# A change to a kernel

A Trainium2 kernel in raw Bass. Each change is traced through the code before it is run; then its result is given, and at the end why.

## The inputs

From the reference program:

~~~python
D_MODEL = 1024
BATCH = 1
SEQ = 512
DEPTH = 2
N_META = 16
HG_HEADS = 8
HG_KDIM = 128
HG_VDIM = 128
HG_WIDTH = HG_HEADS * HG_VDIM
HG_QK_WIDTH = HG_HEADS * HG_KDIM
CHUNK = 16
AT_HEADS = 8
AT_HEAD_DIM = 64
AT_WIDTH = AT_HEADS * 2 * AT_HEAD_DIM
MIX_WIDTH = HG_WIDTH + AT_WIDTH
Q_BLOCK = 128
ROPE_THETA = 10000.0
NORM_EPS = 1e-6
F_FLOOR = 1e-30
IN_COLS = (HG_QK_WIDTH, HG_QK_WIDTH, HG_QK_WIDTH, HG_WIDTH, HG_WIDTH,
           AT_WIDTH, AT_WIDTH, AT_WIDTH, AT_WIDTH)
IN_WIDTH = 9216
kernel_name = "hymba_hgrn2_diffattn_encoder"
_drawn_inputs = setup_inputs
def setup_inputs(seed: int = 0) -> dict:
    key = jax.random.key(seed)
    ks = jax.random.split(key, 10)
    f32 = jnp.float32
    return {
        "x": jax.random.normal(ks[0], (BATCH, SEQ, D_MODEL), f32),
        "meta_tokens": jax.random.normal(ks[1], (N_META, D_MODEL), f32),
        "norm_g": 1.0 + 0.02 * jax.random.normal(ks[2], (DEPTH, D_MODEL), f32),
        "w_in": jax.random.normal(ks[3], (DEPTH, D_MODEL, IN_WIDTH), f32) * D_MODEL ** -0.5,
        "hg_lb_logits": jax.random.normal(ks[4], (DEPTH, 2, HG_QK_WIDTH), f32),
        "hg_norm_g": 1.0 + 0.02 * jax.random.normal(ks[5], (DEPTH, HG_VDIM), f32),
        "diff_lambda": 0.1 * jax.random.normal(ks[6], (DEPTH, 4, AT_HEAD_DIM), f32),
        "diff_subln_g": 1.0 + 0.02 * jax.random.normal(ks[7], (DEPTH, 2 * AT_HEAD_DIM), f32),
        "w_out": jax.random.normal(ks[8], (DEPTH, MIX_WIDTH, D_MODEL), f32) * MIX_WIDTH ** -0.5,
        "final_norm_g": 1.0 + 0.02 * jax.random.normal(ks[9], (D_MODEL,), f32),
    }
def setup_inputs(seed=0):
    import zlib
    import numpy as np
    out = dict(_drawn_inputs(seed))
    spreads = {}
    factors = {'hg_norm_g': 4.737, 'diff_subln_g': 6.23, 'final_norm_g': 2.855}
    for name, (base, spread) in spreads.items():
        noise = np.random.default_rng([zlib.crc32(name.encode()), seed]).standard_normal(out[name].shape)
        drawn = base * np.exp(spread * noise) if base else spread * noise
        out[name] = jnp.asarray(drawn.astype(out[name].dtype))
    for name, factor in factors.items():
        out[name] = (out[name] * factor).astype(out[name].dtype)
    return out
~~~

## The kernel

This version passes the check below. Parts that the changes do not touch are left out, as marked.

~~~python
import math
from contextlib import ExitStack
import concourse.bass as bass
import numpy as np
from concourse import mybir
P = 128
DEPTH = 2
D_MODEL = 1024
N_META = 16
SEQ = 512
T = N_META + SEQ
HALF = T // 2
HG_HEADS = 8
AT_HEADS = 8
AT_HEAD_DIM = 64
HEADS = HG_HEADS + AT_HEADS
KT = D_MODEL // P
# ... lines 18 to 21 left out
ROPE_THETA = 10000.0
N_CHUNKS = SEQ // P
LEVELS = 8
# ... lines 25 to 27 left out
LAST = DEPTH - 1
# ... lines 29 to 31 left out
TOTALS_AT = {}
# ... lines 33 to 36 left out
TOTALS = _at
EARLY_TILES = 4
EARLY_K = KT - 1
# ... lines 40 to 49 left out
UNITS = layer_units()
LAYER_UNITS = len(UNITS)
FIRST_UNIT = {c: next(i for i, u in enumerate(UNITS) if u[1] == c and u[0] != "outA") for c in range(HEADS)}
OUT_A_END = max(i for i, u in enumerate(UNITS) if u[0] == "outA") + 1
OUT_B = UNITS.index(("outB", HEADS, 0, HEADS - 1))
OUT_LATE = OUT_B + EARLY_TILES
# ... lines 56 to 60 left out
TURN_KEYS = LEVELS + 1
HG_STEPS = LEVELS + 5
KF, KB, QB, QF = range(4)
TURNS = LEVELS - 1
PRODUCTS = LEVELS - 2
NEAR_STEP = 5
COPIES = LEVELS - 2
# ... lines 68 to 86 stand in the diff
def fed_units(c):
    fed = [i for i, u in enumerate(UNITS) if u[3] == c]
# ... lines 89 to 91 left out
def fed_pieces(c):
    first, end = fed_units(c)
    pieces = [(i, k) for i in range(first, end) for k in range(pieces_per_unit(c))]
    if c == HEADS - 1:
        late = EARLY_K - 1
        two_units = [p for p in pieces if p[0] < first + 2]
        pieces = [p for p in two_units if p[1] < late] + [p for p in two_units if p[1] == late] + \
            pieces[len(two_units):]
    return pieces
def pieces_by(c, s):
    if s < 0:
        return 0
    first, last = fed_units(c)
    pieces = (last - first) * pieces_per_unit(c)
    return round(share_fed(c, s) * pieces)
def units_after(c, s):
    earlier, now = pieces_by(c, s - 2), pieces_by(c, s - 1)
    last = {i: at for at, (i, _) in enumerate(fed_pieces(c))}
    return [i for i, at in last.items() if earlier <= at < now]
def unit_of(tile):
    return next(i for i, u in enumerate(UNITS) if u[0] == "outB" and u[2] == tile)
def short(l, what):
    return l == LAST and what in REAL_ONLY
def query_chunks(l):
    return N_CHUNKS + (l < LAST)
def before(a, full, per):
    return full * min(a, LAST * per) + (full - 1) * max(a - LAST * per, 0)
def turned(n):
    return before(n, 2, HEADS)
def gated_by(l, what, c):
    at = l * (3 * HG_HEADS + AT_HEADS)
# ... lines 123 to 137 left out
    for i, at in sorted(LANDED.items()):
        while at in taken:
# ... lines 140 to 144 left out
def late_by(c, s, steps):
    return [i for i in LANDED if LANDED[i] + steps.get(UNITS[i][0], steps["any"]) == HG_STEPS * c + s]
def units_taken(c, s):
    return late_by(c, s, {"av": 0 if c == HG_HEADS else 1, "any": 0})
def units_gated(c, s):
    return [i for i in late_by(c, s, {"any": 1}) if UNITS[i][0] in ("zf", "zb", "g", "ag")]
def units_raised(c, s):
    return [i for i in RAISED if RAISED[i] == HG_STEPS * c + s]
def units_cut(c, s):
# ... lines 154 to 162 stand in the diff
                  level_masks, identity, rope, out_t):
    f32 = mybir.dt.float32
# ... lines 165 to 170 left out
    N_CUT = 3
    ctx = ExitStack()
# ... lines 173 to 178 stand in the diff
        u_hi = sb("u_hi", [P, KT, T], f32r)
        u_lo = sb("u_lo", [P, KT, T], f32r)
# ... lines 181 to 186 left out
        ident = sb("ident", [P, P])
# ... lines 188 to 197 left out
        lam = sb("lam", [P, DEPTH])
        stage = sb("stage", [P, 2, 2, T])
# ... lines 200 to 205 stand in the diff
        q_raw = qk_dec[:, 1, 0, :]
        k_sum = qk_dec[:, 1, 1, :]
        k_level = qk_dec[:, 0, :, :]
        parity = sb("parity", [P, 2, P], f32r)
        q_level = sb("q_level", [P, 2, T])
        q_stack = sb("q_stack", [P, 2, T], f32r)
        k_stack = sb("k_stack", [P, 2, T], f32r)
        k_low = sb("k_low", [P, 2, T], f32r)
# ... lines 214 to 226 stand in the diff
        o_sums = sb("o_sums", [P, N_CHUNKS + 1])
        o_inv = sb("o_inv", [P, N_CHUNKS + 1])
# ... lines 229 to 232 left out
        sq = mixed_t
        rms_inv = sb("rms_inv", [P, T])
# ... lines 235 to 242 stand in the diff
        main, meta = far[:, 0, :], far[:, 1, :]
        consts_in = sem("consts_in")
# ... lines 245 to 251 left out
        pads_set = sem("pads_set")
# ... lines 253 to 270 left out
        v_turned = sem("v_turned")
        v_ready = sem("v_ready")
# ... lines 273 to 277 left out
        sq_ready = sem("sq_ready")
        o_taken = sem("o_taken")
        o_inv_ready = sem("o_inv_ready")
        o_scaled = sem("o_scaled")
        o_turned = sem("o_turned")
        pool_step = sem("pool_step")
        root_ready = sem("root_ready")
        mixed = sem("mixed")
        mix_hi_ready = sem("mix_hi_ready")
        mix_lo_ready = sem("mix_lo_ready")
        s_done = sem("s_done")
        max_ready = sem("max_ready")
# ... lines 290 to 296 stand in the diff
        h_sq_added = sem("h_sq_added")
        h_sq_summed = sem("h_sq_summed")
# ... lines 299 to 318 left out
        stack_hi = sem("stack_hi")
        stack_lo = sem("stack_lo")
# ... lines 321 to 323 left out
        act_step = sem("act_step")
# ... lines 325 to 337 left out
        comps = (slice(0, AT_HEAD_DIM), slice(AT_HEAD_DIM, P))
        both = slice(0, HALF)
        def chunk(c):
            return slice(N_META + c * P, N_META + (c + 1) * P)
# ... lines 342 to 345 left out
        def last_out(l, j):
# ... lines 347 to 352 stand in the diff
            first = 0 if m < N_META else N_META
            return x[:, :, first:T].rearrange("p a (b h m) -> p a b h m", h=2, m=m)[:, :, :, half, :]
        def block_totals(a, m, half):
            n = (T if m <= N_META else SEQ) // m
# ... lines 357 to 410 left out
        def _(sp):
            def stack_other(a):
# ... lines 413 to 417 left out
                for comp, rows in enumerate(comps):
                    sp.dma_start(k_stack[comps[1 - comp], comp, :].bitcast(f32),
                                 k_stack[rows, comp, :].bitcast(f32)).then_inc(stacked, 16)
# ... lines 421 to 448 left out
        def _(pool):
            pool.memset(ones[:, :], 1.0).then_inc(ones_set, 1)
            pool.memset(eps_count[:, :], D_MODEL * NORM_EPS).then_inc(ones_set, 1)
            pool.memset(o_sums[:, :], 0.0).then_inc(ones_set, 1)
            pool.memset(minus_half[:, :], -0.5).then_inc(ones_set, 1)
            pool.memset(v_meta[:, :], 0.0).then_inc(pads_set, 1)
            pool.memset(score_meta[:, :], 0.0).then_inc(pads_set, 1)
# ... lines 456 to 461 stand in the diff
                if n > 0:
                    pool.wait_ge(o_scaled, n)
                pool.tensor_scalar(o_inv[:, :], o_sums[:, :], P * NORM_EPS, None, ALU.add)\
# ... lines 465 to 468 left out
            def cut_mixed(n):
                pool.wait_ge(mix_hi_ready, n + 1)
                ts = tokens(n // HEADS, "outA")
# ... lines 472 to 482 stand in the diff
        def _(act):
            own = [0]
            first_squares = [0]
            def step(ins):
                own[0] += 1
                ins.then_inc(act_step, 1)
                return own[0]
# ... lines 490 to 555 left out
            def gate(l, i):
# ... lines 557 to 560 left out
                if what in ("zf", "zb"):
# ... lines 562 to 568 left out
                    act.wait_ge(act_step, w)
                    act.activation(a, a, ACT.Identity, scale=one_minus_lb[:, l, row:row + 1],
                                   bias=lb[:, l, row:row + 1]).then_inc(gated, 1)
                    act.activation(ops[:, c % 2, (KF, KB)[d], :], b, ACT.Copy,
                                   scale=one_minus_lb[:, l, row:row + 1]).then_inc(k_scaled, 1)
                elif what in ("g", "ag"):
# ... lines 575 to 577 left out
                    else:
                        act.activation(a, b, ACT.Tanh, scale=0.5).then_inc(gated, 1)
            def copy_v(n):
# ... lines 581 to 586 stand in the diff
                for j in range(chunks):
                    rows = P if j < N_CHUNKS else N_META
                    ins = act.activation(o_rows[0:rows, j, :], o_rows[0:rows, j, :], ACT.Copy,
                                         scale=o_inv[0:rows, j:j + 1])
                    if j < chunks - 1:
                        step(ins)
                    else:
                        ins.then_inc(o_scaled, 1)
            def copy_first_level(g):
# ... lines 596 to 598 left out
                act.activation(score[:, :, :], pair[:, 0, :].rearrange("p (c n) -> p c n", c=N_CHUNKS),
                               ACT.Copy).then_inc(level_read, 1)
            def raise_dots(g):
                act.wait_ge(dots_ready, 2 * (g + 1))
                act.activation(dots_hi[:, :, :], dots, ACT.Copy).then_inc(dots_raised, 1)
            def copy_keys(g, c, lv):
# ... lines 605 to 610 left out
                act.activation(dst, halves_of(c, KF, m, first, T - first), ACT.Copy).then_inc(k_copied, 1)
            def copy_queries(g, c, lv):
# ... lines 613 to 618 left out
                act.activation(dst, halves_of(c, QB, m, first, T - first), ACT.Copy).then_inc(q_copied, 1)
            def hgrn(l, c, s):
# ... lines 621 to 630 left out
                if s == TURN_KEYS:
                    copy_v(n)
                    act.wait_ge(k_turned, 2 * g + 1)
                    act.activation(cols[:, 0:4, :], pair[:, 0, :].rearrange("p (c n) -> p c n", c=4),
                                   ACT.Copy).then_inc(k_ready, 1)
# ... lines 636 to 641 left out
                if s == HG_STEPS - 1:
                    if n > 0:
                        act.wait_ge(o_turned, turned(n))
                    act.wait_ge(o_done, g + 1)
                    chunks = query_chunks(l)
# ... lines 647 to 651 left out
                    ins.then_inc(o_taken, 1)
                    act.wait_ge(o_taken, n + 1)
                    for j in range(chunks):
                        rows = P if j < N_CHUNKS else N_META
                        ins = act.activation(cols[0:rows, j, :], o_rows[0:rows, j, :], ACT.Square,
                                             accum_out=o_sums[0:rows, j:j + 1])
                        if j < chunks - 1:
# ... lines 659 to 678 stand in the diff
                        act.wait_ge(p_ready, chunks_before + i - 1)
# ... lines 680 to 712 stand in the diff
                    act.activation((q_stack, k_stack)[i][rows, comp, :], gate_f[rows, i, :], ACT.Copy)\
                        .then_inc(stack_hi, 1)
            def round_mixed(l, c):
# ... lines 716 to 718 left out
                act.wait_ge(mixed, n + 1)
# ... lines 720 to 726 stand in the diff
                if k == 0:
# ... lines 728 to 734 left out
            for l in range(DEPTH):
# ... lines 736 to 748 left out
                for c in range(HEADS):
                    for s in range(steps_of(c)):
# ... lines 751 to 760 left out
                        for i in units_raised(c, s):
# ... lines 762 to 767 stand in the diff
                k = 0
                for i in range(OUT_LATE, LAYER_UNITS):
# ... lines 770 to 794 left out
        def _(dve):
            own = [0]
            def step(ins):
                own[0] += 1
                ins.then_inc(dve_step, 1)
                return own[0]
# ... lines 801 to 977 left out
            def finish_turn(l, i):
# ... lines 979 to 984 left out
                after(w)
# ... lines 986 to 998 stand in the diff
                dve.wait_ge(level_read, products_done(g, lv - 1))
# ... lines 1000 to 1101 left out
            def scale_output(n):
                dve.wait_ge(o_inv_ready, n + 1)
                rows = o_rows[:, 0:N_CHUNKS, :]
                ins = dve.tensor_tensor(rows, rows, o_inv[:, 0:N_CHUNKS].unsqueeze(2)
                                        .to_broadcast([P, N_CHUNKS, P]), ALU.mult)
                if n // HEADS < LAST:
                    step(ins)
                    rows = o_rows[0:N_META, N_CHUNKS, :]
                    ins = dve.tensor_scalar(rows, rows, o_inv[0:N_META, N_CHUNKS:N_CHUNKS + 1], None, ALU.mult)
                ins.then_inc(o_scaled, 1)
            def gate_main(l, c):
                n = l * HEADS + c
                gain = g_hg[:, l:l + 1] if c < HG_HEADS else g_at[:, l:l + 1]
                dve.wait_ge(o_turned, turned(n) + 1)
                dve.wait_ge(stage_read, 3 * n + 3)
                if n > 0:
                    dve.wait_ge(mix_lo_ready, n)
                ins = dve.scalar_tensor_tensor(mixed_t[:, N_META:T], main[:, :], gain,
                                               gates[:, c % 2, N_META:T], ALU.mult, ALU.mult)
                if l < LAST:
                    step(ins)
                else:
                    ins.then_inc(mixed, 1)
            def gate_meta(l, c):
                if l == LAST:
                    return
                gain = g_hg[:, l:l + 1] if c < HG_HEADS else g_at[:, l:l + 1]
                dve.wait_ge(o_turned, turned(l * HEADS + c) + 2)
                dve.scalar_tensor_tensor(mixed_t[:, 0:N_META], meta[:, 0:N_META], gain,
                                         gates[:, c % 2, 0:N_META], ALU.mult, ALU.mult).then_inc(mixed, 1)
# ... lines 1132 to 1166 left out
            def row_max(a, i, comp):
                rows = P if i < 4 else N_META
                dve.wait_ge(s_done, 2 * before(a, 5, AT_HEADS) + 2 * i + comp + 1)
                dve.tensor_reduce(neg_max[0:rows, i % 2, comp:comp + 1], pair[0:rows, :, both],
                                  axis=mybir.AxisListType.XY, op=ALU.max, negate=True)\
                    .then_inc(max_ready, 1)
            def attend(l, c, s):
# ... lines 1174 to 1201 stand in the diff
                cut_u_low(0, k)
                if k == 0:
# ... lines 1204 to 1210 left out
            for l in range(DEPTH):
# ... lines 1212 to 1223 left out
                for c in range(HEADS):
                    for s in range(steps_of(c)):
# ... lines 1226 to 1230 left out
                        (hgrn if c < HG_HEADS else attend)(l, c, s)
                        if c == 0 and s == 1:
                            follow(l, len(HG_TILES) - 1)
                        if l == c == 0 and s == TURN_KEYS:
# ... lines 1235 to 1243 stand in the diff
                            if i not in ahead:
# ... lines 1245 to 1255 stand in the diff
                    follow(l, i)
                for i in range(OUT_LATE, OUT_C):
                    cut_after(l, [i])
                for i in range(OUT_C, LAYER_UNITS - (l == LAST)):
# ... lines 1260 to 1279 left out
        def _(pe):
            def piece(l, i, k):
                what, c, j, _ = UNITS[i]
                t = l * LAYER_UNITS + i
                if k == 0:
                    pe.wait_ge(lo_cut, t + 1)
                    if i == THIRD_UNIT:
                        if l > 0:
                            pe.wait_ge(last_added, l * (EARLY_TILES - 1))
                    elif t >= 2:
                        pe.wait_ge(evacuated[t % 2], evac_count(t - 2))
                    if what == "outA":
                        pe.wait_ge(mix_lo_ready, l * HEADS + HG_HEADS)
                if i == OUT_B or (i == OUT_LATE and k == EARLY_K):
                    pe.wait_ge(mix_lo_ready, l * HEADS + HG_HEADS + k + 1)
                last_k = (EARLY_K if OUT_B <= i < OUT_LATE else KT) - 1
                tile = k
                if i == 0:
                    tile = tile_order(l)[k]
                    pe.wait_ge(u_lo_ready, l * KT + k + 1)
                hi, lo = (mix_hi, mix_lo) if what in ("outA", "outB") else (u_hi, u_lo)
                wh, wl = w_hi[:, t % N_CUT, tile, :], w_lo[:, t % N_CUT, tile, :]
                for w, x, p in ((wh, hi, 0), (wh, lo, 1), (wl, hi, 2)):
                    for n, cols_n in enumerate((slice(N_META, T),) if short(l, what) else halves):
                        out = result(t)[:, n, 0:SEQ if short(l, what) else HALF]
                        ins = pe.matmul(out, w, x[:, tile, cols_n],
                                        start=(k == 0 and p == 0), stop=(k == last_k and p == 2))
                if k == last_k:
                    ins.then_inc(unit_done, 1)
            def last_piece(l, tile):
# ... lines 1310 to 1317 left out
                for w, x, p in ((wh, mix_hi, 0), (wh, mix_lo, 1), (wl, mix_hi, 2)):
                    for n, cols_n in enumerate((slice(N_META, T),) if l == LAST else halves):
                        out = last_out(l, tile)[:, n, 0:SEQ if l == LAST else HALF]
# ... lines 1321 to 1328 stand in the diff
                for b, keys in enumerate(halves):
                    pe.matmul(far[:, b, both], ones[:, :], sq[:, keys], start=True, stop=False)
# ... lines 1331 to 1419 left out
            def turn_main(n):
                pe.wait_ge(o_scaled, n + 1)
                for j in range(N_CHUNKS):
                    ins = pe.transpose(main[:, j * P:(j + 1) * P], o_rows[:, j, :], ident[:, :])
                ins.then_inc(o_turned, 1)
            def turn_meta(n):
                if n // HEADS == LAST:
                    return
                pe.transpose(meta[:, 0:P], o_rows[:, N_CHUNKS, :], ident[:, :])\
                    .then_inc(o_turned, 1)
            def hgrn(l, c, s):
# ... lines 1431 to 1455 left out
                elif s == TURN_KEYS + 1:
                    pe.wait_ge(level_read, products_done(g, LEVELS - 1))
# ... lines 1458 to 1475 left out
                elif s == HG_STEPS - 1:
                    pe.wait_ge(states_ready, g + 1)
                    if c > 0:
                        pe.wait_ge(mixed, n)
# ... lines 1480 to 1489 left out
                    if l < LAST:
                        out = meta[:, 0:P]
# ... lines 1492 to 1502 stand in the diff
                        pe.wait_ge(states_ready, (l + 1) * HG_HEADS)
                if i < chunks:
                    rows = P if i < 4 else N_META
                    cs = chunk(i) if i < 4 else slice(0, N_META)
                    if s > 0:
                        pe.wait_ge(exp_done, 2 * chunks_before + s)
                    for b, keys in enumerate(halves):
                        pe.matmul(pair[0:rows, b, both], q_stack[:, comp, cs], k_stack[:, comp, keys],
                                  start=True, stop=False)
# ... lines 1512 to 1544 stand in the diff
                for i in range(len(HG_TILES)):
                    for k in range(KT):
                        piece(l, i, k)
                        if i == 1 and k == (KT - 3 if l == 0 else 1):
# ... lines 1549 to 1565 stand in the diff
                last_piece(l, 1)
                for i in range(OUT_C + 1, LAYER_UNITS - (l == LAST)):
# ... lines 1568 to 1589 left out
    group = {"q": 0, "zf": 1, "zb": 2, "v": 3, "g": 4, "aq": 5, "ak": 6, "av": 7, "ag": 8}
# ... lines 1591 to 1610 left out
    inv = np.float32(ROPE_THETA) ** (-np.arange(0, AT_HEAD_DIM, 2, dtype=np.float32) / np.float32(AT_HEAD_DIM))
# ... lines 1612 to 1617 left out
    return masks, np.eye(P, dtype=np.float32), rope
# ... lines 1619 to 1649 left out
~~~

## The check

Each version is built for the chip and then run in the instruction-level simulator with its race detector on. The run must end, and the outputs must be finite and agree with the reference within bounds. A version can fail by a data race, a semaphore race, a deadlock, NaN or inf, wrong values, a read of memory that it has not written, or a refusal by the build. The simulator fills memory that was never written with NaN and refuses most reads of bytes that still belong to an earlier tile.

## Change 1, to the kernel above

~~~diff
--- before.py
+++ after.py
@@ -68,19 +68,19 @@
 READY = LEVELS + 1
 AT_STEPS = 2 * 6 + 1
 HG_FEED = (2, 4, 5, 3, 3, 3, 4, 3, 3, 3, 3, 3, 2)
-AT_FEED = (3, 3, 3, 2, 2, 3, 2, 3, 2, 3, 2, 2, 2)
-LAST_FEED = (3, 3, 3, 3, 2, 2, 2, 2, 2, 2, 2, 1, 1)
+AT_FEED = (3, 3, 3, 2, 3, 2, 2, 2, 3, 3, 2, 2, 2)
+LAST_FEED = (3, 3, 3, 2, 2, 2, 2, 2, 2, 3, 2, 1, 1)
 STACK_AFTER = {FIRST_UNIT[c] + (12 if c == HG_HEADS + 1 else 6): c - HG_HEADS for c in range(HG_HEADS, HEADS)}
 def steps_of(c):
     return HG_STEPS if c < HG_HEADS else AT_STEPS
 def mix_step(c):
-    return HG_STEPS - 2 if c < HG_HEADS else 2 if c == HG_HEADS else 3
+    return HG_STEPS - 2 if c < HG_HEADS else 1 if c == HG_HEADS else 3
 def stack_steps(l, c):
-    last = 2 * query_chunks(l) - 1
-    return (LEVELS, TURN_KEYS + 1) if c < HG_HEADS else (last, last + 1)
-def low_steps(l, c):
-    last = 2 * query_chunks(l) - 1
-    return (TURN_KEYS + 1, TURN_KEYS + 2) if c < HG_HEADS else (last + 1, last + 1)
+    return (LEVELS, TURN_KEYS + 1) if c < HG_HEADS else (2 * query_chunks(l) - 1, TURN_KEYS + 1)
+def turn_main_step(c):
+    return 1 if c == HG_HEADS else 2
+def after_pieces(c, s):
+    return 1 if s in (3, 10, 11, 12) else 2
 def share_fed(c, s):
     shares = HG_FEED if c < HG_HEADS else AT_FEED if c < HEADS - 1 else LAST_FEED
     return sum(shares[:s + 1]) / sum(shares)
@@ -154,9 +154,9 @@
     return [i for i in RAISED if RAISED[i] + 1 == HG_STEPS * c + s]
 def units_followed(c, s):
     wide = c == HG_HEADS
-    return late_by(c, s, {"ak": 2 if wide else 1, "ag": 2 if wide else 3, "outA": 0, "outB": 0, "any": 2})
+    return late_by(c, s, {"ak": 2, "ag": 2 if wide else 3, "outA": 0, "outB": 0, "any": 2})
 def split_turn(c, i):
-    return c == HG_HEADS or c > HG_HEADS + 1 and UNITS[i][0] == "ak"
+    return c == HG_HEADS or c > HG_HEADS + 1
 def turns_finished(c, s):
     return [i for i in units_followed(c, s - 1) if UNITS[i][0] in ("aq", "ak") and split_turn(c + 1, i)]
 def encoder_trunk(nc, x_t, w_units, norm_g, lb_logits, hg_gain, lambdas, at_gain, final_g,
@@ -173,6 +173,8 @@
     with ctx:
         def sb(name, shape, dt=f32):
             return ctx.enter_context(nc.sbuf_tensor(name, shape, dt))
+        def over(name, shape, at):
+            return nc.alloc_sbuf_tensor_at(name, shape, f32r, offset=at)
         def sem(name):
             return ctx.enter_context(nc.semaphore(name))
         h = sb("h", [P, KT, T])
@@ -200,6 +202,7 @@
         gate_f = sb("gate_f", [P, 3, T])
         totals = sb("totals", [P, 2, TOTALS])
         decay = sb("decay", [P, 4, T])
+        ops_at = nc.sbuf_base
         ops = sb("ops", [P, 2, 4, T])
         qk_dec = sb("qk_dec", [P, 2, 2, T])
         dots = decay[:, 0:2, :]
@@ -214,13 +217,23 @@
         gates = sb("gates", [P, 2, T])
         dots_hi, dots_lo = q_stack, k_stack
         v_t = sb("v_t", [P, T])
+        v_main_at = nc.sbuf_base
         v_main = sb("v_main", [P, N_CHUNKS, P])
+        v_hi = over("v_hi", [P, N_CHUNKS, P], v_main_at)
+        v_meta_at = nc.sbuf_base
         v_meta = sb("v_meta", [P, P])
+        v_meta_hi = over("v_meta_hi", [P, P], v_meta_at)
         cols = sb("cols", [P, 2 * N_CHUNKS, P])
         state_f = sb("state_f", [P, N_CHUNKS, P])
         state_b = sb("state_b", [P, N_CHUNKS, P])
         lam_in = state_f[:, :, :].rearrange("p a (b d) -> p a b d", b=2)
         lam_prod = state_b[:, 0:DEPTH, :].rearrange("p a (b d) -> p (a b) d", b=2)
+        pair_cols = 2 * P + N_META
+        p_hi = over("p_hi", [P, N_CHUNKS + 1, pair_cols], ops_at)
+        p_lo = over("p_lo", [P, N_CHUNKS + 1, pair_cols], ops_at + 4 * 5 * pair_cols)
+        v_lo = over("v_lo", [P, N_CHUNKS, P], ops_at + 4 * 10 * pair_cols)
+        o_t = ops[:, :, :, :].rearrange("p a b t -> p (a b t)")[:, 10 * pair_cols + SEQ:10 * pair_cols + SEQ + T]
+        v_meta_lo = sb("v_meta_lo", [P, P], f32r)
         score = sb("score", [P, N_CHUNKS, P])
         score_meta = sb("score_meta", [P, P])
         o_rows = sb("o_rows", [P, N_CHUNKS + 1, P])
@@ -235,8 +248,8 @@
         eps_count = sb("eps_count", [P, 1])
         warm = sb("warm", [P, 1])
         neg_max = sb("neg_max", [P, 2, 2])
-        row_sum = sb("row_sum", [P, 2, 2])
-        row_inv = sb("row_inv", [P, 2, 2])
+        row_sum = sb("row_sum", [P, N_CHUNKS + 1, 2])
+        row_inv = sb("row_inv", [P, N_CHUNKS + 1, 2])
         proj = [ctx.enter_context(nc.psum_tensor(f"proj{i}", [P, 2, 512], f32)) for i in range(2)]
         pair = ctx.enter_context(nc.psum_tensor("pair", [P, 2, 512], f32))
         far = ctx.enter_context(nc.psum_tensor("far", [P, 2, 512], f32))
@@ -290,7 +303,11 @@
         exp_done = sem("exp_done")
         p_ready = sem("p_ready")
         p_turned = sem("p_turned")
-        pt_ready = sem("pt_ready")
+        pt_hi = sem("pt_hi")
+        pt_lo = sem("pt_lo")
+        v_lo_ready = sem("v_lo_ready")
+        rows_done = sem("rows_done")
+        rows_read = sem("rows_read")
         pv_done = sem("pv_done")
         pv_read = sem("pv_read")
         h_sq = sem("h_sq")
@@ -347,6 +364,17 @@
             return pair if j % 2 == 0 else proj[(l * LAYER_UNITS + OUT_C) % 2]
         def squares(j):
             return slice((j % N_CHUNKS) * P, (j % N_CHUNKS + 1) * P)
+        def group(l, g):
+            return range(2 * g, query_chunks(l) if g else 2)
+        def group_cols(l, g):
+            return sum(P if j < N_CHUNKS else N_META for j in group(l, g))
+        def in_group(j):
+            at = (j % 2) * P if j < N_CHUNKS else 2 * P
+            return slice(at, at + (P if j < N_CHUNKS else N_META))
+        def in_o_t(j):
+            return slice(j * P, j * P + (P if j < N_CHUNKS else N_META))
+        def turned_p(rows):
+            return far.rearrange("p a n -> p (a n)")[:, 0:5 * P].rearrange("p (k n) -> p k n", k=5)[:, :, 0:rows]
         def two(ap):
             return ap.rearrange("p (h n) -> p h n", h=2)
         def block_half(x, m, half):
@@ -456,6 +484,7 @@
             pool.memset(cols[:, 7, :], 0.0).then_inc(pads_set, 1)
             pool.memset(o_rows[:, N_CHUNKS, :], 0.0).then_inc(pads_set, 1)
             pool.memset(k_low[:, :, :].bitcast(f32), 0.0).then_inc(pads_set, 1)
+            pool.memset(v_meta_lo[:, :].bitcast(f32), 0.0).then_inc(pads_set, 1)
             pool.memset(parity[:, :, :].bitcast(f32), 0.0).then_inc(pads_set, 1)
             def invert_rms(n):
                 pool.wait_ge(sq_ready, n + 1)
@@ -472,11 +501,24 @@
                 pool.tensor_tensor(mix_lo[:, n % 8, ts], mixed_t[:, ts],
                                    mix_hi[:, n % 8, ts].bitcast(f32), ALU.subtract)\
                     .then_inc(mix_lo_ready, 1)
+            def stack_low(a):
+                for i in range(2):
+                    for comp, rows in enumerate(comps):
+                        pool.wait_ge(stack_hi, 4 * a + 2 * i + comp + 1)
+                        low = gate_f[rows, 2, :] if i == 0 else k_low[rows, comp, :]
+                        pool.tensor_tensor(low, gate_f[rows, i, :],
+                                           (q_stack, k_stack)[i][rows, comp, :].bitcast(f32),
+                                           ALU.subtract).then_inc(stack_lo, 1)
+                        pool.wait_ge(stack_lo, 4 * a + 2 * i + comp + 1)
             for l in range(DEPTH):
                 for c in range(HEADS):
                     n = l * HEADS + c
+                    if c == HG_HEADS - 1:
+                        stack_low(l * AT_HEADS)
                     if c > 0:
                         cut_mixed(n - 1)
+                    if HG_HEADS <= c < HEADS - 1:
+                        stack_low(l * AT_HEADS + c + 1 - HG_HEADS)
                     invert_rms(n)
                 cut_mixed(l * HEADS + HEADS - 1)
         @block.scalar
@@ -581,6 +623,11 @@
                 act.wait_ge(v_turned, n + 1)
                 step(act.activation(v_main[:, :, :], main[:, :].rearrange("p (c n) -> p c n", c=4), ACT.Copy))
                 act.activation(v_meta[0:N_META, :], meta[0:N_META, 0:P], ACT.Copy).then_inc(v_ready, 1)
+            def raise_v(n):
+                act.wait_ge(v_turned, n + 1)
+                step(act.activation(v_hi[:, :, :], main[:, :].rearrange("p (c n) -> p c n", c=4),
+                                    ACT.Copy))
+                act.activation(v_meta_hi[0:N_META, :], meta[0:N_META, 0:P], ACT.Copy).then_inc(v_ready, 1)
             def scale_output(n):
                 act.wait_ge(o_inv_ready, n + 1)
                 chunks = query_chunks(n // HEADS)
@@ -659,20 +706,52 @@
                             step(ins)
                         else:
                             ins.then_inc(sq_ready, 1)
-            def copy_turned(a, j, chunks_before):
+            def raise_turned(j, chunks_before):
                 rows = P if j < 4 else N_META
                 act.wait_ge(p_turned, chunks_before + j + 1)
-                step(act.activation(cols[:, 0:4, 0:rows],
-                                    main[:, :].rearrange("p (c n) -> p c n", c=4)[:, :, 0:rows],
-                                    ACT.Copy))
-                act.activation(cols[0:N_META, 4, 0:rows], meta[0:N_META, 0:rows], ACT.Copy)\
-                    .then_inc(pt_ready, 1)
+                act.activation(p_hi[:, :, in_group(j)], turned_p(rows), ACT.Copy).then_inc(pt_hi, 1)
+            def take_values(l, a, g):
+                act.wait_ge(pv_done, 2 * a + g + 1)
+                cols_n = group_cols(l, g)
+                act.activation(o_t[:, 2 * P * g:2 * P * g + cols_n], meta[:, P:P + cols_n], ACT.Copy)\
+                    .then_inc(pv_read, 1)
+            def take_rows(l, c, g):
+                n, a = l * HEADS + c, l * AT_HEADS + c - HG_HEADS
+                if g == 0:
+                    act.wait_ge(o_turned, turned(n))
+                    act.wait_ge(mix_lo_ready, n)
+                act.wait_ge(rows_done, 2 * a + g + 1)
+                last = group(l, g)[-1]
+                for j in group(l, g):
+                    rows = P if j < 4 else N_META
+                    ins = act.activation(o_rows[0:rows, j, :], meta[0:rows, P + (j - 2 * g) * P:P + (j - 2 * g + 1) * P],
+                                         ACT.Copy, scale=row_inv[0:rows, j, 0:1])
+                    if j < last:
+                        step(ins)
+                    else:
+                        ins.then_inc(o_taken if g else rows_read, 1)
+            def square_rows(l, c, g):
+                n, a = l * HEADS + c, l * AT_HEADS + c - HG_HEADS
+                last = query_chunks(l) - 1
+                for j in group(l, g):
+                    rows = P if j < 4 else N_META
+                    if j == group(l, g)[0]:
+                        act.wait_ge(act_step, own[0])
+                        act.wait_ge(o_taken if g else rows_read, n + 1 if g else a + 1)
+                    ins = act.activation(sq[0:rows, squares(j)], o_rows[0:rows, j, :], ACT.Square,
+                                         accum_out=o_sums[0:rows, j:j + 1])
+                    if j < last:
+                        step(ins)
+                    else:
+                        ins.then_inc(sq_ready, 1)
             def attend(l, c, s):
                 n, a = l * HEADS + c, l * AT_HEADS + c - HG_HEADS
                 i, comp = s // 2, s % 2
                 chunks, chunks_before = query_chunks(l), before(a, 5, AT_HEADS)
+                if s == 0 and l < LAST and c > HG_HEADS:
+                    take_rows(l, c - 1, 1)
                 if comp == 1 and i == chunks - 1:
-                    copy_turned(a, i - 1, chunks_before)
+                    raise_turned(i - 1, chunks_before)
                 if i < chunks:
                     rows = P if i < 4 else N_META
                     if comp == 0 and i >= 2:
@@ -680,33 +759,23 @@
                     act.wait_ge(max_ready, 2 * chunks_before + 2 * i + comp + 1)
                     act.activation(two(decay[0:rows, 2 * (i % 2) + comp, :]), pair[0:rows, :, both],
                                    ACT.Exp, bias=neg_max[0:rows, i % 2, comp:comp + 1],
-                                   accum_out=row_sum[0:rows, i % 2, comp:comp + 1]).then_inc(exp_done, 1)
-                if s == 1:
-                    copy_v(n)
-                if comp == 0 and 2 <= i < 2 + chunks:
-                    j = i - 2
-                    rows = P if j < 4 else N_META
-                    if j == 0:
-                        act.wait_ge(o_turned, turned(n))
-                        act.wait_ge(mix_lo_ready, n)
-                    act.wait_ge(pv_done, chunks_before + j + 1)
-                    inv = row_inv[0:rows, j % 2, 0:1]
-                    act.activation(o_rows[0:rows, j, :], meta[0:rows, 0:P], ACT.Copy, scale=inv)\
-                        .then_inc(pv_read if j < chunks - 1 else o_taken, 1)
-                    if j < chunks - 1:
-                        act.wait_ge(pv_read, before(a, 4, AT_HEADS) + j + 1)
-                    else:
-                        act.wait_ge(o_taken, n + 1)
-                        act.wait_ge(act_step, first_squares[0])
-                    act.activation(sq[0:rows, squares(j)], o_rows[0:rows, j, :], ACT.Square,
-                                   accum_out=o_sums[0:rows, j:j + 1])\
-                        .then_inc(act_step if j < chunks - 1 else sq_ready, 1)
-                    if j < chunks - 1:
-                        own[0] += 1
-                    if j == 0:
-                        first_squares[0] = own[0]
+                                   accum_out=row_sum[0:rows, i, comp:comp + 1]).then_inc(exp_done, 1)
+                if s == 0:
+                    raise_v(n)
+                    if l < LAST and c > HG_HEADS:
+                        square_rows(l, c - 1, 1)
                 if comp == 1 and 1 <= i < 1 + chunks and i != chunks - 1:
-                    copy_turned(a, i - 1, chunks_before)
+                    raise_turned(i - 1, chunks_before)
+                if s == 6:
+                    take_values(l, a, 0)
+                if s == 2 * chunks + 2:
+                    take_values(l, a, 1)
+                if s == 8:
+                    take_rows(l, c, 0)
+                    square_rows(l, c, 0)
+                if s == 11 and l == LAST:
+                    take_rows(l, c, 1)
+                    square_rows(l, c, 1)
             def stack_high(l, c, i):
                 act.wait_ge(stage_read, 3 * (l * HEADS + c) + i + 1)
                 for comp, rows in enumerate(comps):
@@ -720,7 +789,7 @@
                 ts = tokens(l, "outA")
                 act.activation(mix_hi[:, c % 8, ts], mixed_t[:, ts], ACT.Copy).then_inc(mix_hi_ready, 1)
             act.wait_ge(ones_set, 4)
-            act.wait_ge(pads_set, 6)
+            act.wait_ge(pads_set, 7)
             load_root_table()
             for k in range(KT):
                 cut_u_high(0, k)
@@ -762,6 +831,9 @@
                             raise_next(l * LAYER_UNITS + i)
                 for i in units_raised(HEADS, 0):
                     raise_next(l * LAYER_UNITS + i)
+                if l < LAST:
+                    take_rows(l, HEADS - 1, 1)
+                    square_rows(l, HEADS - 1, 1)
                 round_mixed(l, HEADS - 1)
                 act.wait_ge(act_step, own[0])
                 load_root_table()
@@ -986,13 +1058,22 @@
                 if c > HG_HEADS:
                     dve.wait_ge(stack_lo, 4 * (l * AT_HEADS + c - HG_HEADS))
                 dve.tensor_tensor(gate_f[:, 0 if what == "aq" else 1, ts], a, b, ALU.add).then_inc(stage_read, 1)
-            def stack_low(a, i):
-                for comp, rows in enumerate(comps):
-                    dve.wait_ge(stack_hi, 4 * a + 2 * i + comp + 1)
-                    low = gate_f[rows, 2, :] if i == 0 else k_low[rows, comp, :]
-                    dve.tensor_tensor(low, gate_f[rows, i, :],
-                                      (q_stack, k_stack)[i][rows, comp, :].bitcast(f32),
-                                      ALU.subtract).then_inc(stack_lo, 1)
+            def cut_v(n):
+                dve.wait_ge(v_ready, n + 1)
+                step(dve.tensor_tensor(v_lo[:, :, :], main[:, :].rearrange("p (c n) -> p c n", c=4),
+                                       v_hi[:, :, :].bitcast(f32), ALU.subtract))
+                dve.tensor_tensor(v_meta_lo[0:N_META, :], meta[0:N_META, 0:P], v_meta_hi[0:N_META, :].bitcast(f32), ALU.subtract)\
+                    .then_inc(v_lo_ready, 1)
+            def cut_turned(l, c, s):
+                a = l * AT_HEADS + c - HG_HEADS
+                chunks, chunks_before = query_chunks(l), before(a, 5, AT_HEADS)
+                j = (s - 3) // 2
+                if s % 2 == 0 or not 0 <= j < chunks:
+                    return
+                rows = P if j < 4 else N_META
+                dve.wait_ge(pt_hi, chunks_before + j + 1)
+                dve.tensor_tensor(p_lo[:, :, in_group(j)], turned_p(rows), p_hi[:, :, in_group(j)].bitcast(f32),
+                                  ALU.subtract).then_inc(pt_lo, 1)
             def copy_level(g, lv):
                 dve.wait_ge(level_done, products_done(g, lv))
                 src = pair[:, lv % 2, :].rearrange("p (c n) -> p c n", c=N_CHUNKS)
@@ -1174,28 +1255,33 @@
                 a = l * AT_HEADS + c - HG_HEADS
                 i, comp = s // 2, s % 2
                 chunks, chunks_before = query_chunks(l), before(a, 5, AT_HEADS)
+                first = c == HG_HEADS
+                if s == 2 and l < LAST and not first:
+                    scale_output(l * HEADS + c - 1)
                 if i < chunks:
                     row_max(a, i, comp)
-                if s == 1:
+                if s == 0 and first or s == 1 and l == LAST and not first:
                     scale_output(l * HEADS + c - 1)
-                elif s == 2:
-                    gate_main(l, c - 1)
-                    gate_meta(l, c - 1)
+                if s == (0 if first else 1):
+                    cut_v(l * HEADS + c)
                 if comp == 0 and 1 <= i < 1 + chunks:
                     j = i - 1
                     r = slice(0, P if j < 4 else N_META)
                     dve.wait_ge(exp_done, 2 * chunks_before + 2 * j + 2)
-                    w = step(dve.reciprocal(row_inv[r, j % 2, :], row_sum[r, j % 2, :]))
+                    w = step(dve.reciprocal(row_inv[r, j, :], row_sum[r, j, :]))
                     after(w)
-                    w = step(dve.scalar_tensor_tensor(row_inv[r, j % 2, 1:2], row_inv[r, j % 2, 1:2],
-                                                      lam[r, l:l + 1], row_sum[r, j % 2, 0:1],
+                    w = step(dve.scalar_tensor_tensor(row_inv[r, j, 1:2], row_inv[r, j, 1:2],
+                                                      lam[r, l:l + 1], row_sum[r, j, 0:1],
                                                       ALU.mult, ALU.mult))
                     if j >= 2:
                         dve.wait_ge(p_turned, chunks_before + j - 1)
                     after(w)
                     e0, e1 = decay[r, 2 * (j % 2), :], decay[r, 2 * (j % 2) + 1, :]
-                    dve.scalar_tensor_tensor(qk_dec[r, j % 2, 0, :], e1, row_inv[r, j % 2, 1:2], e0,
+                    dve.scalar_tensor_tensor(qk_dec[r, j % 2, 0, :], e1, row_inv[r, j, 1:2], e0,
                                              ALU.mult, ALU.add).then_inc(p_ready, 1)
+                if s == turn_main_step(c):
+                    gate_main(l, c - 1)
+                    gate_meta(l, c - 1)
             dve.wait_ge(gain_in, 16)
             after(step(dve.tensor_scalar(g_in[:, :, :], g_in[:, :, :], math.sqrt(D_MODEL), None, ALU.mult)))
             for k in range(KT):
@@ -1235,9 +1321,6 @@
                             prepare_gains()
                         for i in turns_finished(c, s):
                             finish_turn(l, i)
-                        for i in range(2):
-                            if s == low_steps(l, c)[i] and HG_HEADS <= c + 1 < HEADS:
-                                stack_low(l * AT_HEADS + c + 1 - HG_HEADS, i)
                         for i in units_taken(c, s):
                             evacuate(l, i)
                         for i in units_followed(c, s):
@@ -1245,11 +1328,16 @@
                                 follow(l, i)
                         if c != HG_HEADS:
                             cut_after(l, units_cut(c, s))
-                scale_output(l * HEADS + HEADS - 1)
+                        if c >= HG_HEADS:
+                            cut_turned(l, c, s)
+                if l == LAST:
+                    scale_output(l * HEADS + HEADS - 1)
                 for i in units_left(HEADS - 1):
                     follow(l, i)
                 cut_after(l, units_cut(HEADS, 0))
                 cut_after(l, units_cut(HEADS, 1))
+                if l < LAST:
+                    scale_output(l * HEADS + HEADS - 1)
                 gate_main(l, HEADS - 1)
                 gate_meta(l, HEADS - 1)
                 for i in range(OUT_LATE, OUT_C):
@@ -1321,8 +1409,8 @@
                         ins = pe.matmul(out, w, x[:, EARLY_K, cols_n],
                                         start=(p == 0), stop=(p == 2))
                 ins.then_inc(last_done if tile < EARLY_TILES - 1 else unit_done, 1)
-            def feed(l, c, s):
-                for i, k in fed_pieces(c)[pieces_by(c, s - 1):pieces_by(c, s)]:
+            def feed(l, c, s, first=0, end=None):
+                for i, k in fed_pieces(c)[pieces_by(c, s - 1):pieces_by(c, s)][first:end]:
                     piece(l, i, k)
             def sum_squares(n):
                 pe.wait_ge(h_sq_added, (n + 1) * (KT - 2))
@@ -1492,11 +1580,54 @@
                         pe.matmul(out, score_meta[:, :], v_meta[:, :], start=True, stop=False)
                         ins = pe.matmul(out, ops[:, c % 2, QB, 0:P], state_b[:, 0, :], start=False, stop=True)
                     ins.then_inc(o_done, 1)
+            def turn_p(l, c, j):
+                n, a = l * HEADS + c, l * AT_HEADS + c - HG_HEADS
+                chunks_before = before(a, 5, AT_HEADS)
+                rows = P if j < 4 else N_META
+                if j == 0:
+                    pe.wait_ge(mixed, n)
+                else:
+                    pe.wait_ge(pt_lo, chunks_before + j)
+                if j == 2:
+                    pe.wait_ge(pv_read, 2 * a + 1)
+                if j == 3:
+                    pe.wait_ge(rows_read, a + 1)
+                pe.wait_ge(p_ready, chunks_before + j + 1)
+                p = qk_dec[0:rows, j % 2, 0, :]
+                for kk in range(4):
+                    pe.transpose(main[:, kk * P:kk * P + rows], p[:, chunk(kk)], ident[0:rows, 0:rows])
+                pe.transpose(meta[:, 0:rows], p[:, 0:P], ident[0:rows, 0:rows])\
+                    .then_inc(p_turned, 1)
+            def weigh_values(l, c, g):
+                a = l * AT_HEADS + c - HG_HEADS
+                chunks_now = before(a, 5, AT_HEADS) + group(l, g)[-1] + 1
+                pe.wait_ge(v_lo_ready, a + 1)
+                pe.wait_ge(pt_lo, chunks_now)
+                cols_n = group_cols(l, g)
+                out = meta[:, P:P + cols_n]
+                for kk in range(4):
+                    for at, (v, p) in enumerate(((v_hi, p_hi), (v_hi, p_lo), (v_lo, p_hi))):
+                        pe.matmul(out, v[:, kk, :], p[:, kk, 0:cols_n], start=(kk == at == 0), stop=False)
+                pe.matmul(out, v_meta_hi[:, :], p_hi[:, 4, 0:cols_n], start=False, stop=False)
+                pe.matmul(out, v_meta_hi[:, :], p_lo[:, 4, 0:cols_n], start=False, stop=False)
+                pe.matmul(out, v_meta_lo[:, :], p_hi[:, 4, 0:cols_n], start=False, stop=True).then_inc(pv_done, 1)
+            def rows_back(l, c, g):
+                a = l * AT_HEADS + c - HG_HEADS
+                pe.wait_ge(pv_read, 2 * a + g + 1)
+                if g == 0:
+                    pe.wait_ge(pt_lo, before(a, 5, AT_HEADS) + 3)
+                for j in group(l, g):
+                    rows = P if j < 4 else N_META
+                    ins = pe.transpose(meta[0:rows, P + (j - 2 * g) * P:P + (j - 2 * g + 1) * P], o_t[:, in_o_t(j)],
+                                       ident[:, :])
+                ins.then_inc(rows_done, 1)
             def attend(l, c, s):
                 n, a = l * HEADS + c, l * AT_HEADS + c - HG_HEADS
                 i, comp = s // 2, s % 2
                 chunks, chunks_before = query_chunks(l), before(a, 5, AT_HEADS)
                 if s == 0:
+                    if l < LAST and c > HG_HEADS:
+                        rows_back(l, c - 1, 1)
                     pe.wait_ge(stacked, 16 * 4 * (a + 1))
                     pe.wait_ge(stack_lo, 4 * (a + 1))
                     if c == HG_HEADS:
@@ -1512,33 +1643,26 @@
                         ins = pe.matmul(pair[0:rows, b, both], q_stack[:, comp, cs], k_low[:, comp, keys],
                                         start=False, stop=True)
                     ins.then_inc(s_done, 1)
-                if s == 1:
+                if comp == 1 and 2 <= i < 1 + chunks:
+                    turn_p(l, c, i - 1)
+            def attend_later(l, c, s):
+                n, a = l * HEADS + c, l * AT_HEADS + c - HG_HEADS
+                if s == 0:
                     turn_v(l, c)
-                if s == 2:
-                    pe.wait_ge(v_ready, n + 1)
+                if s == turn_main_step(c):
+                    pe.wait_ge(v_lo_ready, a + 1)
                     turn_main(n - 1)
                     turn_meta(n - 1)
-                if comp == 0 and 2 <= i < 2 + chunks:
-                    j = i - 2
-                    pe.wait_ge(pt_ready, chunks_before + j + 1)
-                    for kk in range(4):
-                        pe.matmul(meta[:, 0:P], cols[:, kk, :], v_main[:, kk, :],
-                                  start=(kk == 0), stop=False)
-                    pe.matmul(meta[:, 0:P], cols[:, 4, :], v_meta[:, :],
-                              start=False, stop=True).then_inc(pv_done, 1)
-                if comp == 1 and 1 <= i < 1 + chunks:
-                    j = i - 1
-                    rows = P if j < 4 else N_META
-                    if j == 0:
-                        pe.wait_ge(mixed, n)
-                    else:
-                        pe.wait_ge(pv_read, before(a, 4, AT_HEADS) + j)
-                    pe.wait_ge(p_ready, chunks_before + j + 1)
-                    p = qk_dec[0:rows, j % 2, 0, :]
-                    for kk in range(4):
-                        pe.transpose(main[:, kk * P:kk * P + rows], p[:, chunk(kk)], ident[0:rows, 0:rows])
-                    pe.transpose(meta[0:N_META, 0:rows], p[:, 0:N_META], ident[0:rows, 0:rows])\
-                        .then_inc(p_turned, 1)
+                if s == 3:
+                    turn_p(l, c, 0)
+                if s == 6:
+                    weigh_values(l, c, 0)
+                if s == 8:
+                    rows_back(l, c, 0)
+                if s == 2 * query_chunks(l) + 2:
+                    weigh_values(l, c, 1)
+                if s == 11 and l == LAST:
+                    rows_back(l, c, 1)
             for l in range(DEPTH):
                 if l == 0:
                     warm_up()
@@ -1549,17 +1673,23 @@
                             sum_squares(l)
                 for c in range(HEADS):
                     for s in range(steps_of(c)):
-                        (hgrn if c < HG_HEADS else attend)(l, c, s)
-                        feed(l, c, s)
-                for k in range(EARLY_K - 2):
-                    piece(l, OUT_LATE, k)
-                pe.wait_ge(o_taken, (l + 1) * HEADS)
-                turn_main(l * HEADS + HEADS - 1)
-                turn_meta(l * HEADS + HEADS - 1)
-                for k in range(EARLY_K - 2, EARLY_K):
-                    piece(l, OUT_LATE, k)
-                for k in range(EARLY_K):
-                    piece(l, OUT_LATE + 1, k)
+                        if c < HG_HEADS:
+                            hgrn(l, c, s)
+                            feed(l, c, s)
+                        else:
+                            attend(l, c, s)
+                            feed(l, c, s, 0, after_pieces(c, s))
+                            attend_later(l, c, s)
+                            feed(l, c, s, after_pieces(c, s))
+                rows_at, main_at = (1, EARLY_K + 2) if l < LAST else (None, EARLY_K - 2)
+                for at, (i, k) in enumerate([(OUT_LATE + j, k) for j in range(2) for k in range(EARLY_K)]):
+                    if at == rows_at:
+                        rows_back(l, HEADS - 1, 1)
+                    if at == main_at:
+                        pe.wait_ge(o_taken, (l + 1) * HEADS)
+                        turn_main(l * HEADS + HEADS - 1)
+                        turn_meta(l * HEADS + HEADS - 1)
+                    piece(l, i, k)
                 piece(l, OUT_LATE, EARLY_K)
                 piece(l, OUT_LATE + 1, EARLY_K)
                 last_piece(l, 0)
~~~

### Trace

1. The diff in order.
 - Feed shares, mix_step (1 for head 8), stack_steps, turn_main_step and after_pieces; low_steps goes.
 - units_followed and split_turn change.
 - `over` aliases: v_hi on v_main, v_meta_hi on v_meta; p_hi, p_lo and v_lo on ops. o_t is a slice of ops itself. v_meta_lo is new.
 - row_sum and row_inv grow to 5 rows.
 - New semaphores pt_hi, pt_lo, v_lo_ready, rows_done, rows_read; pt_ready goes.
 - Pool: one more memset, and stack_low moved from DVE.
 - ACT: raise_v, raise_turned, take_values, take_rows, square_rows; pads wait 7.
 - DVE: cut_v, cut_turned, moved scale_output and gates.
 - PE: turn_p, weigh_values, rows_back, split feed, new layer tail.

2. Overlay sizes. ops holds 2·4·528 = 4224 words. p_hi is 5·272 = 1360 words, p_lo ends at 2720, v_lo at 3232, and o_t at 3232+528 = 3760. All fit. The growth is about 560 bytes; the total cannot be formed.

3. Do the overlays meet live HGRN operands? Head 7 uses ops[:, 1] (words 2112 on), and v_lo is written first, by cut_v in head 8. It waits `v_ready`, ACT waited `v_turned`, and PE issued turn_v after head 7's ops matmuls. The Trainium skill states that matmuls complete in program order. p_hi and p_lo follow p_turned, later still. Layer 1's ops writers come after head 15's o_taken, which follows the PE reads. This closes on the printed lines.

4. Unwritten bytes. turn_p writes all 128 rows of slot 4: `pe.transpose(meta[:, 0:rows], p[:, 0:P], ...)`. Rows 16 to 127 therefore hold real keys, multiplied by v_meta_hi and v_meta_lo. Both have zero rows there: v_meta's memset through the shared bytes, and the new memset of v_meta_lo. ACT waits pads_set 7, and the printed memsets number v_meta, score_meta, cols, o_rows, k_low, v_meta_lo, parity = 7. Group 0 reads columns 0:256, filled by j = 0, 1. Group 1 reads 0:272, filled by j = 2, 3, 4 (256:272). In layer 1 it reads 256. Every column read is written.

5. Bank layout of far. turned_p covers flat 0:640, that is main plus meta 0:128. Values sit at meta 128:384 or 128:400. rows_back uses meta 128 + (j−2g)·128, ending at 512 for j = 4. No overrun. weigh_values' start clears bits, not data, by the Trainium skill's PSUM page, so meta 0:128 is not damaged; those bytes are already consumed anyway.

6. Is a far bank touched by PE while ACT or DVE reads it? Layer 0, head a:
 - s=3 turn_p(0) waits `mixed` n, so gate reads of main and meta are over.
 - s=5 turn_p(1) waits pt_lo +1; cut_turned signals after its read, and it waited pt_hi, so ACT is done too.
 - s=6 weigh_values waits pt_lo +2.
 - s=7 turn_p(2) waits pt_lo +2 and pv_read 2a+1, so take_values has read.
 - s=8 rows_back waits pt_lo +3 and pv_read.
 - s=9 turn_p(3) waits rows_read a+1 and pt_lo +3.
 - s=11 turn_p(4) waits pt_lo +4; s=12 weigh_values waits +5.
 - Next head s=0: rows_back waits pv_read 2a+2.
 Then turn_v writes far while ACT may still read rows. Its waits are left out; the old last reader of meta also signalled o_taken, and the new last reader keeps that signal. No printed line shows a conflict.

7. Overwrites of p_hi. j=2 overwrites columns 0:128 after p_turned 3, whose transpose followed pv_read 2a+1, hence after weigh_values 0. The next head's j=0 follows weigh_values 1 in PE completion order. v_hi and v_lo are rewritten only after the next v_turned, likewise behind weigh_values 1. Closed.

8. row_inv across heads. take_rows(c−1, 1) reads rows 2 to 4 at ACT s=0, before the exps whose exp_done DVE waits on before rewriting any row. ACT is strict FIFO per the skill. The value's production reaches ACT through p_ready, p_turned, pt_hi/pt_lo, pv_done, pv_read and rows_done. row_sum rows 0 to 4 are rewritten only after max_ready, issued by DVE behind its reads.

9. Semaphore counts. pv_done and pv_read rise by two per head, matching 2a+g+1. rows_done rises by two. rows_read rises once, o_taken once, and sq_ready once since `last` is the final chunk. pt_hi and pt_lo rise once per chunk, 5 then 4 per head; `before(a, 5, AT_HEADS)` agrees.

10. Squares. square_rows waits `own[0]` and rows_read or o_taken before reading. j=4 reuses squares(0), after the act_step wait. take_rows waits mix_lo_ready n before sq, which is mixed_t, is written. o_sums was consumed earlier through o_turned n. Closed.

11. Deadlock in a head of layer 0, c > 8. PE s=0 does rows_back, scores, feed, turn_v. ACT s=0 does take_rows, exp, raise_v, square. DVE s=1 does cut_v, and s=2 scale_output. Pool, after stack_low(c) in the preceding head, does invert_rms(n−1), needing that sq_ready. PE s=2 turn_main needs o_scaled and v_lo_ready, both earlier in DVE order. DVE then gates, ACT rounds at s=3, and PE turn_p(0) comes at s=3 after one feed piece. DVE's cut_turned closes its step after evacuations and cuts. No cycle.

12. Head 8: DVE s=0 scale_output, cut_v; s=1 row_max then gate. PE s=1 scores need only exp of s=0, then turn_main. Even if ACT's round_mixed precedes its exp at s=1, the gate does not need that exp. Last layer: turn_p ends at s=9, weigh_values 1 at s=10, rows_back and take_rows at s=11; every partner step exists within 13.

13. Pool moves. At c = 7 stack_low waits stack_hi from ACT steps 8 and 10 of head 7; cut_mixed(6) follows, and its round is at step 11. Nothing printed needs it sooner. Does Pool overwrite k_low while PE reads it? stack_hi for k comes at s=10, after ACT's last exp waited DVE's max, which waited s_done. gate_f[:, 2] is read by the earlier copies, finished before PE's `stacked` wait passed. Does DVE overwrite gate_f under Pool? finish_turn waits stack_lo 4·(…), and for head 9 DVE passed row_max behind PE's stack_lo wait. Any use of gate_f slot 2 by head 7's own steps lies in omitted lines.

14. Operand legality. cut_turned and cut_v take one PSUM and one SBUF input on DVE. Pool's stack_low names SBUF only. PSUM writes stay on PE. Transposes use identity slices matching 128 or 16 rows, and o_t's 16 columns yield 16 partitions.

15. Layer 0 tail. PE runs one piece, then rows_back, eight more pieces, then waits o_taken. ACT takes rows after units_raised, and DVE does cut_after(HEADS, 0) and (HEADS, 1) before its moved scale_output, so weight cuts for unit OUT_LATE+1 are not placed behind the turn on those lines. The exact cut set is in omitted lines. In the last layer the turn stays at index 5, its former place.

16. Weighing. No fault follows from the printed lines. The riskiest new access is PE's reuse of the far banks between turned probabilities, values and rows; turn_p's waits on pt_lo, pv_read and rows_read close it. Residual risk sits in turn_v's unseen wait, gate_f slot 2 and the tail's cut set. The forecast is a pass.

Verdict before the run: it passes the check (chance of passing: 77 in 100).

### Result

The version read memory that it had not written, or went out of bounds.

~~~text
RuntimeError: Attempt to read data for sbuf tensor v_meta_hi_50 (id: 43) accessed memory that's potentially conflicting with
  - v_meta (line 175, 
~~~

## Why change 1 failed

Another version passed the same check. Against the failing version:

~~~diff
--- before.py
+++ after.py
@@ -220,9 +220,8 @@
         v_main_at = nc.sbuf_base
         v_main = sb("v_main", [P, N_CHUNKS, P])
         v_hi = over("v_hi", [P, N_CHUNKS, P], v_main_at)
-        v_meta_at = nc.sbuf_base
         v_meta = sb("v_meta", [P, P])
-        v_meta_hi = over("v_meta_hi", [P, P], v_meta_at)
+        v_meta_hi = sb("v_meta_hi", [P, P], f32r)
         cols = sb("cols", [P, 2 * N_CHUNKS, P])
         state_f = sb("state_f", [P, N_CHUNKS, P])
         state_b = sb("state_b", [P, N_CHUNKS, P])
@@ -484,6 +483,7 @@
             pool.memset(cols[:, 7, :], 0.0).then_inc(pads_set, 1)
             pool.memset(o_rows[:, N_CHUNKS, :], 0.0).then_inc(pads_set, 1)
             pool.memset(k_low[:, :, :].bitcast(f32), 0.0).then_inc(pads_set, 1)
+            pool.memset(v_meta_hi[:, :].bitcast(f32), 0.0).then_inc(pads_set, 1)
             pool.memset(v_meta_lo[:, :].bitcast(f32), 0.0).then_inc(pads_set, 1)
             pool.memset(parity[:, :, :].bitcast(f32), 0.0).then_inc(pads_set, 1)
             def invert_rms(n):
@@ -789,7 +789,7 @@
                 ts = tokens(l, "outA")
                 act.activation(mix_hi[:, c % 8, ts], mixed_t[:, ts], ACT.Copy).then_inc(mix_hi_ready, 1)
             act.wait_ge(ones_set, 4)
-            act.wait_ge(pads_set, 7)
+            act.wait_ge(pads_set, 8)
             load_root_table()
             for k in range(KT):
                 cut_u_high(0, k)
~~~

The message names a read of `v_meta_hi` that meets bytes of `v_meta`. `v_meta_hi = over("v_meta_hi", [P, P], v_meta_at)` lays the new name over `v_meta`. Under the new name the only printed writer is `raise_v`, `act.activation(v_meta_hi[0:N_META, :], ...)`, which covers rows 0 to 15. `weigh_values` then multiplies `v_meta_hi[:, :]`, all 128 rows. Rows 16 to 127 were last written as `v_meta`, by `pool.memset(v_meta[:, :], 0.0)`. The likely reader is the first such matmul; the message does not name the instruction, and `cut_v` reads only the 16 written rows.

The deciding rule comes from the check and the message: most reads are refused when their bytes still belong to another tensor, and this one was. `v_hi` over `v_main` escapes because `raise_v` writes all of it.

Hunk 1 gives `v_meta_hi` its own space, hunk 2 zeroes all its rows, and hunk 3 raises the wait to 8, the number of memsets that now raise `pads_set`. For the checker this is a full cure.

By the printed lines a chip would have read the zeros of the `v_meta` memset: `copy_v` too writes only rows 0 to 15, and ACT waits on `pads_set`. Zero has the same bits in both types, so only the checker objects (not run on a chip).

The trace in hindsight. Step 4 went wrong. It reached the exact rows, then closed on "v_meta's memset through the shared bytes". That assumed a write under one name counts as a write under an aliased name, which the check denies: it "refuses most reads of bytes that still belong to an earlier tile". Listing the writers of `v_meta_hi` by name would have shown it before the run: `raise_v` writes `v_meta_hi[0:N_META, :]`, while `weigh_values` reads `v_meta_hi[:, :]`. The new `pool.memset(v_meta_lo[:, :].bitcast(f32), 0.0)` beside it, with no partner for `v_meta_hi`, was a further sign.

Step 2 treated the overlays as a matter of size alone, and step 3 asked only whether live data is overwritten; neither asked which name owns the bytes. Step 16 was false in "No fault follows from the printed lines": the writer and the reader of `v_meta_hi` are both printed. It ranked the `far` banks as riskiest and missed this access. The recounted figures hold: seven memsets on `pads_set`, 3760 of 4224 words in `ops`, about 560 bytes of growth. The trace named no second fault.

To carry over. When a change lays a new tensor over an existing one, compare the rows and columns written under the new name with those read under it; padding zeroed under the old name does not count for this checker, even where the bytes are right.
